# A change to a kernel

A Trainium2 kernel in Tile. Each change is traced through the code before it is run; then its result is given, and at the end why.

## The reference

~~~python
import math
import jax, jax.numpy as jnp
from jax import lax
import numpy as np
D_MODEL = 2048
BATCH = 1
SEQ = 512
DEPTH = 1
D_MIX = D_MODEL
ATTN_WIDTH = D_MIX // 2
CONV_WIDTH = D_MIX - ATTN_WIDTH
HEAD_DIM = 128
N_ATTN_HEADS = ATTN_WIDTH // HEAD_DIM
CONV_KERNEL = 31
Q_BLOCK = 128
RMS_EPS = 1e-6
LN_EPS = 1e-5
IN_SPLITS = [ATTN_WIDTH, 2 * ATTN_WIDTH, 3 * ATTN_WIDTH, 4 * ATTN_WIDTH,
             4 * ATTN_WIDTH + CONV_WIDTH, 4 * ATTN_WIDTH + 2 * CONV_WIDTH]
D_IN = 4 * ATTN_WIDTH + 3 * CONV_WIDTH
kernel_name = "hybrid_stickbreak_conformer_layer"
def _rmsnorm(x, g):
    xf = x.astype(jnp.float32)
    y = xf * lax.rsqrt(jnp.mean(xf * xf, axis=-1, keepdims=True) + RMS_EPS)
    return (y * g.astype(jnp.float32)).astype(x.dtype)
def _layernorm(x, g, b):
    xf = x.astype(jnp.float32)
    mu = jnp.mean(xf, axis=-1, keepdims=True)
    var = jnp.mean(jnp.square(xf - mu), axis=-1, keepdims=True)
    y = (xf - mu) * lax.rsqrt(var + LN_EPS)
    return (y * g.astype(jnp.float32) + b.astype(jnp.float32)).astype(x.dtype)
def _stick_breaking_attention(q, k, v):
    B, S, H, D = q.shape
    n_blk = S // Q_BLOCK
    scale = 1.0 / math.sqrt(D)
    kh = k.transpose(0, 2, 1, 3)
    vh = v.transpose(0, 2, 1, 3)
    qb = q.reshape(B, n_blk, Q_BLOCK, H, D).transpose(1, 0, 3, 2, 4)
    starts = jnp.arange(n_blk, dtype=jnp.int32) * Q_BLOCK
    key_pos = jnp.arange(S, dtype=jnp.int32)
    def one_block(args):
        qblk, t0 = args
        z = jnp.einsum('bhqd,bhkd->bhqk', qblk, kh,
                       preferred_element_type=jnp.float32) * scale
        q_pos = t0 + jnp.arange(Q_BLOCK, dtype=jnp.int32)
        causal = key_pos[None, :] < q_pos[:, None]
        log_1m_beta = jnp.where(causal, -jax.nn.softplus(z), 0.0)
        suffix = lax.cumsum(log_1m_beta, axis=3, reverse=True) - log_1m_beta
        log_a = jax.nn.log_sigmoid(z) + suffix
        a = jnp.where(causal, jnp.exp(log_a), 0.0).astype(vh.dtype)
        o = jnp.einsum('bhqk,bhkd->bhqd', a, vh, preferred_element_type=jnp.float32)
        return o.astype(vh.dtype)
    out = lax.map(one_block, (qb, starts))
    return out.transpose(1, 0, 3, 2, 4).reshape(B, S, H * D)
def _conformer_conv(u, g_glu, conv_w, conv_b, ln_g, ln_b, w_pw2, b_pw2):
    h = u * jax.nn.sigmoid(g_glu)
    C = h.shape[-1]
    h = lax.conv_general_dilated(
        h, conv_w.astype(h.dtype), window_strides=(1,),
        padding=[(CONV_KERNEL - 1, 0)],
        dimension_numbers=('NWC', 'WIO', 'NWC'),
        feature_group_count=C) + conv_b
    h = _layernorm(h, ln_g, ln_b)
    h = jax.nn.silu(h)
    return h @ w_pw2 + b_pw2
def setup_inputs(seed: int = 0) -> dict:
    key = jax.random.key(seed)
    ks = jax.random.split(key, 11)
    x = jax.random.normal(ks[0], (BATCH, SEQ, D_MODEL), jnp.float32)
    g_pre = 1.0 + 0.02 * jax.random.normal(ks[1], (D_MODEL,), jnp.float32)
    w_in = jax.random.normal(ks[2], (D_MODEL, D_IN), jnp.float32) * D_MODEL ** -0.5
    conv_w = jax.random.normal(ks[3], (CONV_KERNEL, 1, CONV_WIDTH), jnp.float32) * CONV_KERNEL ** -0.5
    conv_b = 0.02 * jax.random.normal(ks[4], (CONV_WIDTH,), jnp.float32)
    ln_g = 1.0 + 0.02 * jax.random.normal(ks[5], (CONV_WIDTH,), jnp.float32)
    ln_b = 0.02 * jax.random.normal(ks[6], (CONV_WIDTH,), jnp.float32)
    w_pw2 = jax.random.normal(ks[7], (CONV_WIDTH, CONV_WIDTH), jnp.float32) * CONV_WIDTH ** -0.5
    b_pw2 = 0.02 * jax.random.normal(ks[8], (CONV_WIDTH,), jnp.float32)
    w_out = jax.random.normal(ks[9], (D_MIX, D_MODEL), jnp.float32) * D_MIX ** -0.5
    g_post = 1.0 + 0.02 * jax.random.normal(ks[10], (D_MODEL,), jnp.float32)
    return {"x": x, "g_pre": g_pre, "w_in": w_in, "conv_w": conv_w, "conv_b": conv_b,
            "ln_g": ln_g, "ln_b": ln_b, "w_pw2": w_pw2, "b_pw2": b_pw2,
            "w_out": w_out, "g_post": g_post}
def reference(x, g_pre, w_in, conv_w, conv_b, ln_g, ln_b, w_pw2, b_pw2, w_out, g_post):
    B, S, _ = x.shape
    for _layer in range(DEPTH):
        h = _rmsnorm(x, g_pre)
        proj = h @ w_in
        q, k, v, z_att, u, g_glu, z_conv = jnp.split(proj, IN_SPLITS, axis=-1)
        q = q.reshape(B, S, N_ATTN_HEADS, HEAD_DIM)
        k = k.reshape(B, S, N_ATTN_HEADS, HEAD_DIM)
        v = v.reshape(B, S, N_ATTN_HEADS, HEAD_DIM)
        y_att = _stick_breaking_attention(q, k, v) * jax.nn.silu(z_att)
        y_conv = _conformer_conv(u, g_glu, conv_w, conv_b, ln_g, ln_b,
                                 w_pw2, b_pw2) * jax.nn.silu(z_conv)
        y = jnp.concatenate([y_att, y_conv], axis=-1) @ w_out
        x = x + _rmsnorm(y, g_post)
    return x
_drawn_inputs = setup_inputs
def setup_inputs(seed=0):
    import zlib
    import numpy as np
    out = dict(_drawn_inputs(seed))
    spreads = {}
    factors = {'conv_b': 2.804, 'ln_g': 4.752, 'ln_b': 5.604, 'b_pw2': 3.722, 'g_post': 4.055}
    for name, (base, spread) in spreads.items():
        noise = np.random.default_rng([zlib.crc32(name.encode()), seed]).standard_normal(out[name].shape)
        drawn = base * np.exp(spread * noise) if base else spread * noise
        out[name] = __import__('jax').numpy.asarray(drawn.astype(out[name].dtype))
    for name, factor in factors.items():
        out[name] = (out[name] * factor).astype(out[name].dtype)
    return out
~~~

## The kernel

This version passes the check below. Parts that the changes do not touch are left out, as marked.

~~~python
import math
from collections import deque
from contextlib import ExitStack, nullcontext
from functools import partial
import concourse.bass as bass
import concourse.tile as tile
from concourse import mybir
from concourse._compat import with_exitstack
from concourse.masks import make_identity
F32 = mybir.dt.float32
F32R = mybir.dt.float32r
AF = mybir.ActivationFunctionType
ALU = mybir.AluOpType
P = 128
S = 512
D = 2048
KT = D // P
NT = S // P
WID = 1024
CT = WID // P
NH = 8
TAPS = 31
RMS_EPS = 1e-6
LN_EPS = 1e-5
QK_SCALE = 1.0 / math.sqrt(128.0)
LN_EXP = "natural_log_exp_and_others"
C_Q, C_K, C_V, C_ZA, C_U, C_G, C_ZC = (i * WID for i in range(7))
Z_OFF = {3: 0, 2: 512, 0: 896, 1: 1024}
A_OFF = {0: 0, 1: 512, 3: 896, 2: 1024}
ZW = 1280
SOFTMAX_TICKS, SPLIT_TICKS = 4, 2
LATER = 300
SUMS_FROM = 18
# ... lines 34 to 49 left out
):
# ... lines 51 to 53 left out
    const = ctx.enter_context(tc.tile_pool(name="const", bufs=1))
    act8 = ctx.enter_context(tc.tile_pool(name="act8", bufs=8))
    raws = ctx.enter_context(tc.tile_pool(name="raws", bufs=2))
    his = ctx.enter_context(tc.tile_pool(name="his", bufs=2))
    los = ctx.enter_context(tc.tile_pool(name="los", bufs=2))
    t2p = ctx.enter_context(tc.tile_pool(name="t2p", bufs=32))
    small = ctx.enter_context(tc.tile_pool(name="small", bufs=4))
    dram = ctx.enter_context(tc.tile_pool(name="dram", bufs=1, space=bass.MemoryType.DRAM))
    mmp = ctx.enter_context(tc.tile_pool(name="mmp", bufs=4, space=bass.MemoryType.PSUM))
    start, conv_stack = ExitStack(), ExitStack()
    hgp = conv_stack.enter_context(tc.tile_pool(name="hgp", bufs=2))
    trp = start.enter_context(tc.tile_pool(name="trp", bufs=4, space=bass.MemoryType.PSUM))
    early = start.enter_context(tc.tile_pool(name="early", bufs=1))
    att = ExitStack()
    def t2(name, dt=F32):
        return t2p.tile([P, S], dt, tag="t2", name=name)
    def late(name, dt=F32):
        return late_pool.tile([P, S], dt, tag="late", name=name)
    def mm(name):
        return mmp.tile([P, S], F32, tag="mm", name=name)
    def f32(ap):
        return ap.bitcast(F32)
    def split(hi, lo, src, scale=None):
        if scale is None:
            nc.scalar.activation(hi, src, AF.Copy)
            nc.vector.tensor_tensor(out=lo, in0=src, in1=f32(hi), op=ALU.subtract)
        else:
            nc.scalar.activation(hi, src, AF.Copy, scale=scale)
            nc.vector.scalar_tensor_tensor(
                out=lo, in0=src, scalar=scale, in1=f32(hi), op0=ALU.mult, op1=ALU.subtract
            )
    def rsqrt_table(y, v):
        nc.scalar.activation(y, v, AF.Ln)
        nc.scalar.activation(y, y, AF.Exp, scale=-0.5)
    def rsqrt_step(y, v, t):
        if v.shape[1] == 1:
            nc.vector.scalar_tensor_tensor(
                out=t, in0=y, scalar=v, in1=y, op0=ALU.mult, op1=ALU.mult
            )
        else:
            nc.vector.tensor_tensor(out=t, in0=y, in1=y, op=ALU.mult)
            nc.vector.tensor_tensor(out=t, in0=t, in1=v, op=ALU.mult)
        nc.vector.tensor_scalar(out=t, in0=t, scalar1=-0.5, scalar2=1.5, op0=ALU.mult, op1=ALU.add)
        nc.vector.tensor_tensor(out=y, in0=y, in1=t, op=ALU.mult)
    def rsqrt(y, v, t):
        rsqrt_table(y, v)
        rsqrt_step(y, v, t)
    nc.scalar.preload_act_table_set(LN_EXP)
    ident = const.tile([P, P], F32, name="ident")
    make_identity(nc, ident)
    mean_f = const.tile([P, 1], F32, name="mean_f")
    nc.gpsimd.memset(mean_f, 1.0 / WID)
    mean_w = const.tile([P, P], F32R, name="mean_w")
    nc.gpsimd.tensor_copy(mean_w, mean_f.to_broadcast([P, P]))
    xts = [[t2(f"x{m}_{j}") for j in range(4)] for m in range(NT)]
    def load_x(m, *js):
        for j in js:
            nc.sync.dma_start(xts[m][j], xf[m * P : (m + 1) * P, j * S : (j + 1) * S])
    h_hi = [act8.tile([P, 4, S], F32R, tag="act", name=f"h_hi{j}") for j in range(4)]
    h_lo = [act8.tile([P, 4, S], F32R, tag="act", name=f"h_lo{j}") for j in range(4)]
    g_ks = early.tile([12, P], F32, name="g_ks")
    g_col = const.tile([P, 12], F32, name="g_col")
    g_bc = {}
    def turn_g():
        ps = trp.tile([P, S], F32, tag="tr", name="g_col_ps")
        nc.tensor.transpose(ps[:, :12], g_ks, ident[:12, :12])
        nc.vector.tensor_copy(g_col, ps[:, :12])
    def load_g(j):
        g_bc[j] = t2(f"g_bc{j}")
        nc.sync.dma_start(g_bc[j], g_pre[j * S : (j + 1) * S].partition_broadcast(P))
    NV = TAPS + 4
    V_CB, V_LG, V_LB, V_PB = TAPS, TAPS + 1, TAPS + 2, TAPS + 3
    vec = const.tile([P, CT, NV], F32, name="vec")
    rows = []
    def load_vectors():
        for half in range(2):
            cs = slice(half * S, (half + 1) * S)
            rows.append(t2(f"rows{half}")[:NV])
            nc.sync.dma_start(rows[half][0:TAPS], conv_w.rearrange("k o c -> (k o) c")[:, cs])
            for i, src in ((V_CB, conv_b), (V_LG, ln_g), (V_LB, ln_b), (V_PB, b_pw2)):
                nc.sync.dma_start(rows[half][i : i + 1], src[None, cs])
    def turn_vectors():
        ps = mm("vec_ps")
        for c in range(CT):
            nc.tensor.transpose(
                ps[:, c * NV : (c + 1) * NV], rows[c // 4][:, c % 4 * P : (c % 4 + 1) * P],
                ident[:NV, :NV],
            )
        nc.vector.tensor_copy(
            vec, ps[:, : CT * NV].rearrange("p (c v) -> p c v", v=NV)
        )
    sums = [small.tile([P, 4], F32, tag="ss", name=f"ss{m}") for m in range(NT)]
    junk = {}
    def square(m, j, eng=None):
        total = sums[m][:, j : j + 1]
        if eng not in junk:
            junk[eng] = t2("junk")
        if eng is None:
            nc.scalar.activation(junk[eng], xts[m][j], AF.Square, accum_out=total)
        else:
            eng.tensor_tensor_reduce(
                out=junk[eng], in0=xts[m][j], in1=xts[m][j], scale=1.0, scalar=0.0,
                op0=ALU.mult, op1=ALU.add, accum_out=total,
            )
    roots = {}
    def root_sum(m):
        v = small.tile([P, 1], F32, tag="v", name=f"v{m}")
        y = small.tile([P, 1], F32, tag="y", name=f"y{m}")
        nc.vector.reduce_sum(out=v, in_=sums[m], axis=mybir.AxisListType.X)
        nc.vector.tensor_scalar(
            out=v, in0=v, scalar1=1.0 / D, scalar2=RMS_EPS, op0=ALU.mult, op1=ALU.add
        )
        roots[m] = y, v
    def root_table(m):
        rsqrt_table(*roots[m])
    def root(m):
        y, v = roots[m]
        rsqrt_step(y, v, small.tile([P, 1], F32, tag="t", name=f"t{m}"))
        return y
    def scale_x(m, j, y):
        xt = xts[m][j]
        nc.vector.scalar_tensor_tensor(
            out=xt, in0=xt, scalar=y, in1=g_bc[j], op0=ALU.mult, op1=ALU.mult
        )
    whole = early.tile([P, 4, S], F32, name="whole")
    raw_h = {(m, 0): whole[:, :, m * P : (m + 1) * P] for m in range(NT)}
    def turn_x(m, j):
        ps = trp.tile([P, S], F32, tag="tr", name=f"xT{m}_{j}")
# ... lines 182 to 186 left out
        hi, lo = h_hi[j][:, :, ms], h_lo[j][:, :, ms]
# ... lines 188 to 192 left out
        def first_lo():
            nc.vector.tensor_tensor(out=lo, in0=src, in1=f32(hi), op=ALU.subtract)
        def keep_raw():
            if j > 0:
                raw_h[m, j] = t2(f"xw{m}_{j}").rearrange("p (i t) -> p i t", i=4)
            if (m, j) == (0, 0):
                first_lo()
            nc.scalar.copy(raw_h[m, j], src)
        return keep_raw
    rbc, wide = [], []
    def widen_root(m):
        if m == 0:
            wide.append(t2("wide"))
        nc.vector.tensor_copy(
            wide[0][:, m * P : (m + 1) * P], roots[m][0].to_broadcast([P, P])
        )
    def broadcast_roots():
        ps = trp.tile([P, S], F32, tag="tr", name="r_ps")
        for m in range(NT):
            ms = slice(m * P, (m + 1) * P)
            nc.tensor.transpose(ps[:, ms], wide[0][:, ms], ident)
        rbc.append(t2("rbc"))
        nc.scalar.copy(rbc[0], ps)
    def norm_first():
        def norm(x, i, ts):
            nc.vector.scalar_tensor_tensor(
                out=x, in0=x, scalar=g_col[:, i : i + 1], in1=rbc[0][:, ts],
                op0=ALU.mult, op1=ALU.mult,
            )
        def by_tokens(j, m):
            x, ts = raw_h[m, j], slice(m * P, (m + 1) * P)
            for i in range(4):
                norm(x[:, i, :], 4 * j + i, ts)
            return h_hi[j][:, :, ts], h_lo[j][:, :, ts], x
        def by_channels(j, i):
            x = whole[:, i, :]
            norm(x, i, slice(0, S))
            return h_hi[j][:, i, :], h_lo[j][:, i, :], x
# ... lines 231 to 244 left out
    def stream(src, kn, name, ahead=2000):
        ahead = min(ahead, tc.cur_priority - floor[0])
        with tc.high_priority(offset=ahead) if ahead > 0 else nullcontext():
            raw, hi, lo = fetch(src, kn, name)
            split(hi, lo, raw)
        return hi, lo
    def fetch(src, kn, name):
        n = src.shape[1]
        raw = raws.tile([P, kn, n], F32, tag="raw", name=f"r_{name}")
        hi = his.tile([P, kn, n], F32R, tag="hi", name=f"h_{name}")
        lo = los.tile([P, kn, n], F32R, tag="lo", name=f"l_{name}")
        nc.sync.dma_start(raw, src.rearrange("(k p) c -> p k c", p=P))
        return raw, hi, lo
# ... lines 258 to 260 left out
        def __init__(self, load, units):
            self.load, self.units = load, units
    def mm3(ps, w, a, first, last):
        (wh, wl), (ah, al) = w, a
        nc.tensor.matmul(ps, wh, ah, start=first, stop=False)
        nc.tensor.matmul(ps, wh, al, start=False, stop=False)
        latest[0] = nc.tensor.matmul(ps, wl, ah, start=False, stop=last).ins
    def h_at(k, lo=0, hi=S):
        return h_hi[k // 4][:, k % 4, lo:hi], h_lo[k // 4][:, k % 4, lo:hi]
    def pair(c0, post, name):
        ps = {}
        def unit(half, i):
            def go(w):
# ... lines 274 to 277 left out
                for n in range(8):
                    k = n if c0 != C_U else (n + 4) % 8
                    mm3(
                        ps[i], (hi[:, k, cs], lo[:, k, cs]), h_at(half * 8 + k),
                        half == 0 and n == 0, half == 1 and n == 7,
                    )
                if half == 1:
                    post(i, ps[i])
            return go
        for half in range(2):
            src = w_in[half * 1024 : (half + 1) * 1024, c0 : c0 + 256]
            steps.append(Step(
                lambda src=src, half=half: stream(src, 8, f"{name}{half}"),
                [unit(half, 0), unit(half, 1)],
            ))
    bgq = deque()
    sig, conv = {}, {}
    def post_g(c):
        def post(i, ps):
            sig[c + i] = t2(f"sig{c + i}")
            nc.scalar.activation(sig[c + i], ps, AF.Sigmoid)
        return post
    def post_u(c):
        def post(i, ps):
            ct = c + i
            hg = hgp.tile([P, TAPS - 1 + S], F32, tag="hg", name=f"hg{ct}")
            nc.gpsimd.memset(hg[:, : TAPS - 1], 0.0)
            nc.vector.tensor_tensor(out=hg[:, TAPS - 1 :], in0=ps, in1=sig.pop(ct), op=ALU.mult)
            acc = t2(f"acc{ct}")
            conv[ct] = acc
            bgq.append(lambda: nc.vector.tensor_scalar(
                out=acc, in0=hg[:, 0:S], scalar1=vec[:, ct, 0:1],
                scalar2=vec[:, ct, V_CB : V_CB + 1], op0=ALU.mult, op1=ALU.add,
            ))
            for j in range(1, TAPS):
                bgq.append(lambda j=j: nc.vector.scalar_tensor_tensor(
                    out=acc, in0=hg[:, j : j + S], scalar=vec[:, ct, j : j + 1], in1=acc,
                    op0=ALU.mult, op1=ALU.add,
                ))
            bgq.append(lambda: add_to_sum(ct))
        return post
    s_hi, s_lo = {}, {}
    ln_sums = {}
    def add_to_sum(c):
        if c == 1:
            ln_sums[0] = t2("ln_sum")
            nc.gpsimd.tensor_tensor(out=ln_sums[0], in0=conv[0], in1=conv[1], op=ALU.add)
        elif c > 1:
            nc.gpsimd.tensor_tensor(out=ln_sums[0], in0=ln_sums[0], in1=conv[c], op=ALU.add)
    def mean_of(src, name):
        hi, lo = late(f"{name}_hi", F32R), late(f"{name}_lo", F32R)
        split(hi, lo, src)
        ps = mm(f"ln_{name}")
        nc.tensor.matmul(ps, mean_w, hi, start=True, stop=False)
        nc.tensor.matmul(ps, mean_w, lo, start=False, stop=True)
        return ps
    def layer_norm():
        mu = mean_of(ln_sums[0], "mu")
        yield
        sqs = [late(f"ln_sq{c}") for c in range(CT)]
        for c in range(CT):
            nc.vector.tensor_tensor(out=conv[c], in0=conv[c], in1=mu, op=ALU.subtract)
            nc.scalar.activation(sqs[c], conv[c], AF.Square)
            if c >= 2:
                eng = nc.gpsimd if c % 2 == 0 else nc.vector
                eng.tensor_tensor(out=sqs[c % 2], in0=sqs[c % 2], in1=sqs[c], op=ALU.add)
            yield
        nc.vector.tensor_tensor(out=sqs[0], in0=sqs[0], in1=sqs[1], op=ALU.add)
        var = mean_of(sqs[0], "var")
        v, y, t = late("ln_v"), late("ln_y"), late("ln_t")
        nc.vector.tensor_scalar_add(v, var, LN_EPS)
        tc.keep_in_program_order(nc.scalar.preload_act_table_set(LN_EXP))
        rsqrt(y, v, t)
        yield
        for c in range(CT):
            nc.vector.tensor_tensor(out=conv[c], in0=conv[c], in1=y, op=ALU.mult)
            nc.scalar.activation(
                conv[c], conv[c], AF.Silu, scale=vec[:, c, V_LG : V_LG + 1],
                bias=vec[:, c, V_LB : V_LB + 1],
            )
            yield
        for c in range(CT):
            s_hi[c], s_lo[c] = late(f"s_hi{c}", F32R), t2(f"s_lo{c}", F32R)
            split(s_hi[c], s_lo[c], conv[c])
            yield
    v_hi, v_lo, q_parts, k_parts, o_raw = {}, {}, {}, {}, {}
    heads_ready, ticks = deque(), [0]
    def g_src(kg):
        return w_in[kg * S : (kg + 1) * S, C_G : C_G + S]
    def rows_block(kg, m, ps, w, between=()):
        hi, lo = w
        parts = [h_at(kg * 4 + i, m * P, (m + 1) * P) for i in range(4)]
        for i, (a, _) in enumerate(parts):
            nc.tensor.matmul(ps, a, hi[:, i, :], start=kg + i == 0, stop=False, skip_group_check=True)
            nc.tensor.matmul(ps, a, lo[:, i, :], start=False, stop=False, skip_group_check=True)
            if i == 0:
                for f in between:
                    f()
        for i, (_, a) in enumerate(parts):
            last = kg == 3 and i == 3
            latest[0] = nc.tensor.matmul(
                ps, a, hi[:, i, :], start=False, stop=last, skip_group_check=True
            ).ins
    def v_keep(chunk, m, src):
        a, b = t2(f"v_hi{chunk}_{m}", F32R), t2(f"v_lo{chunk}_{m}", F32R)
        v_hi[chunk, m], v_lo[chunk, m] = a, b
        split(a, b, src)
    SUMS = {5: ((0, 0), (0, 1)), 6: (5, (1, 1)), 4: (6, (1, 0)), 7: ((0, 1), (1, 1))}
    PLAIN = {1: (0, 0), 3: (1, 1), 2: (1, 0)}
    def plan_sums(name, fresh, pairs, block):
        made, todo = {}, deque()
        def take_up(q, p, kg):
            return nc.gpsimd.dma_start(made[q, p, kg], block(*SUMS[q][1], p, kg), accum_op=ALU.add)
        def begin(q, p, kg):
            base = SUMS[q][0]
            made[q, p, kg] = dram.tile([P, 4, S], F32, name=f"{name}{q}{p}{kg}")
            return nc.gpsimd.dma_start(
                made[q, p, kg],
                made[base, p, kg] if isinstance(base, int) else block(*base, p, kg),
            )
        for q in fresh:
            for f in (begin, take_up):
                for p in range(pairs):
                    for kg in range(2):
                        todo.append(partial(f, q, p, kg))
        grown = {SUMS[q][0]: q for q in (6, 4) if q not in fresh}
        def loaded_sum(q, p, kg, queue):
            if q in grown:
                made[grown[q], p, kg] = made[q, p, kg]
                queue.append(partial(take_up, grown[q], p, kg))
        return made, todo, loaded_sum
    def sum_next(todo):
        if todo:
            tc.add_manual_dep(
                todo.popleft()().ins, latest[0].name,
                mybir.DependencyInfo(mybir.DependencyClass.Sync, mybir.DependencyReason.DATA),
                reason="not before its step",
            )
    V_ORDER = (5, 1, 2, 6, 3, 7, 4)
    def v_w(r, c, p, kg):
        rows_ = slice((r * 2 + kg) * S, (r * 2 + kg + 1) * S)
        return w_in[rows_, C_V + c * S : C_V + (c + 1) * S].rearrange("(k p) c -> p k c", p=P)
    v_sum, v_sumq, v_loaded = plan_sums("vs", (5, 7), 1, v_w)
    v_form, v_ps, v_part = {}, {}, {}
    kept_form = {
        q: dram.tile([P, CT, S // 2], F32, name=f"kept{q}") for q in (5, 6, 3, 7)
    }
    def as_blocks(t):
        return t.rearrange("p (i t) -> p i t", i=4)
    def early_form(name):
        return as_blocks(early.tile([P, S], F32R, tag="form", bufs=7, name=name))
# ... lines 429 to 458 left out
    def v_stationary(q, k, i):
        if q in (1, 2, 4):
            t = (2 if q == 4 else 0) + i
            return h_at(k if q == 1 else 8 + k, t * P, (t + 1) * P)
        hi, lo = v_form[q, i, k // 4]
        return hi[:, k % 4, :], lo[:, k % 4, :]
    def v_done(q, i):
        ps = v_ps[q, i]
# ... lines 467 to 485 left out
    def v_load(q, kg):
        name = f"v{q}{kg}"
        ahead = min(2000, tc.cur_priority - floor[0])
        with tc.high_priority(offset=ahead):
            raw = raws.tile([P, 4, S], F32, tag="raw", name=f"r_{name}")
            hi = his.tile([P, 4, S], F32R, tag="hi", name=f"h_{name}")
            lo = los.tile([P, 4, S], F32R, tag="lo", name=f"l_{name}")
# ... lines 493 to 500 left out
    def v_unit(q, kg, i):
        def go(w):
            hi, lo = w
            if q == 2 and kg == 0:
                v_ps[q, i] = trp.tile([P, S], F32, tag="tr", name=f"vc{i}")
# ... lines 506 to 523 left out
    def values():
        for q in V_ORDER:
            for kg in range(2):
                steps.append(Step(
                    lambda q=q, kg=kg: v_load(q, kg), [v_unit(q, kg, 0), v_unit(q, kg, 1)]
                ))
    def post_q(h):
        def post(i, ps):
            a, b = t2(f"q_hi{h + i}", F32R), t2(f"q_lo{h + i}", F32R)
            q_parts[h + i] = a, b
            split(a, b, ps, scale=QK_SCALE)
        return post
    def post_k(h):
        def post(i, ps):
            a, b = t2(f"k_hi{h + i}", F32R), t2(f"k_lo{h + i}", F32R)
            k_parts[h + i] = a, b
            split(a, b, ps)
            heads_ready.append((h + i, ticks[0] + 2))
        return post
    def keep_past(t):
        for b in range(NT):
            o = Z_OFF[b] + b * P
            blk = t[:, o : o + P]
            nc.gpsimd.affine_select(
                out=blk, in_=blk, compare_op=ALU.is_gt, fill=0.0, base=0,
                pattern=[[-1, P]], channel_multiplier=1,
            )
    def attend(h):
        (qh, ql), (kh, kl) = q_parts.pop(h), k_parts.pop(h)
        chunk, hs = h // 4, slice((h % 4) * P, (h % 4 + 1) * P)
        z = zp.tile([P, 3 * S], F32, tag="z", name=f"z{h}")
# ... lines 555 to 559 left out
        t1 = attp.tile([P, ZW], F32, tag="t1", name=f"t1_{h}")
        t3 = attp.tile([P, ZW], F32, tag="t3", name=f"t3_{h}")
# ... lines 562 to 570 left out
        for b in range(NT):
            sl = slice(Z_OFF[b], Z_OFF[b] + (b + 1) * P)
            src = t1[:, sl][:, ::-1]
            nc.vector.tensor_tensor_scan(
# ... lines 575 to 579 left out
        keep_past(t3)
        yield
        aps = zp.tile([P, 3 * S], F32, tag="z", name=f"aT{h}")
        for sb in range(NT):
            for b in range(sb, NT):
                o = A_OFF[sb] + (b - sb) * P
                i = Z_OFF[b] + sb * P
                nc.tensor.transpose(aps[:, o : o + P], t3[:, i : i + P], ident)
        ah = attp.tile([P, ZW], F32R, tag="ah", name=f"ah{h}")
        al = attp.tile([P, ZW], F32R, tag="al", name=f"al{h}")
        split(ah, al, aps[:, :ZW])
        yield
        o_ps = op.tile([P, S], F32, tag="o", name=f"o_ps{h}")
        for sb in range(NT):
            w = (NT - sb) * P
            asl = slice(A_OFF[sb], A_OFF[sb] + w)
            mm3(o_ps[:, sb * P :], (v_hi[chunk, sb][:, hs], v_lo[chunk, sb][:, hs]),
                (ah[:, asl], al[:, asl]), sb == 0, sb == NT - 1)
        o_raw[h] = t2(f"o{h}")
        nc.scalar.copy(o_raw[h], o_ps)
        yield
    def attention():
        while True:
            while not heads_ready or ticks[0] < max(heads_ready[0][1], 2 * n_att + 1):
                yield
            h = heads_ready.popleft()[0]
            stages = attend(h)
            for wait in (SOFTMAX_TICKS, SPLIT_TICKS, 0):
                next(stages)
                for _ in range(wait):
                    yield
    Z_ORDER = [(q, which) for q in (1, 5, 2, 6, 3, 7, 4) for which in "ac"]
    Z_FORMS = {(1, "c"): (5, 0, 1), (2, "a"): (6, 0, 0), (6, "c"): (3, 2, 0), (3, "a"): (7, 0, 1)}
    Z_PLACE = {1: (0, 0), 2: (2, 0), 4: (2, 1), 5: (0, 1), 6: (0, 0), 3: (2, 0), 7: (0, 1)}
    z_cols = {"a": C_ZA, "c": C_ZC}
    z_sum, z_loaded, zsumq, zgrow = {}, {}, deque(), deque()
    z_ps, z_nat, turns = {}, {}, deque()
    z_units = [0]
    szc = {}
    def z_w(which):
        def block(r, c, p, kg):
            rows_ = slice((r * 2 + kg) * S, (r * 2 + kg + 1) * S)
            c0 = z_cols[which] + c * S
            return w_in[rows_, c0 : c0 + S].rearrange("(k p) c -> p k c", p=P)
        return block
    for which in "ac":
        z_sum[which], todo, z_loaded[which] = plan_sums(f"z{which}", (5, 7), 1, z_w(which))
        zsumq.extend(todo)
    def load_form(q, j0, half):
        raw = raws.tile([P, CT, S // 2], F32, tag="raw", name=f"r_form{q}")
        nc.sync.dma_start(raw, kept_form[q])
        ts = slice(half * (S // 2), (half + 1) * (S // 2))
        for j in range(2):
            split(h_hi[j0 + j][:, :, ts], h_lo[j0 + j][:, :, ts], raw[:, 4 * j : 4 * j + 4, :])
    def z_load(q, which, kg):
        name = f"z{which}{q}{kg}"
        ahead = min(2000, tc.cur_priority - floor[0])
        with tc.high_priority(offset=ahead):
            if kg == 0 and (q, which) in Z_FORMS:
                load_form(*Z_FORMS[q, which])
            raw = raws.tile([P, 4, S], F32, tag="raw", name=f"r_{name}")
            hi = his.tile([P, 4, S], F32R, tag="hi", name=f"h_{name}")
            lo = los.tile([P, 4, S], F32R, tag="lo", name=f"l_{name}")
            nc.sync.dma_start(
                raw, z_w(which)(*PLAIN[q], 0, kg) if q in PLAIN else z_sum[which][q, 0, kg]
            )
            split(hi, lo, raw)
        z_loaded[which](q, 0, kg, zgrow)
        return hi, lo
    def z_bank(q, which, i):
        name = f"z{which}{q}{i}"
        if q in (7, 4):
            return z_ps[6, which, i]
        if q == 6:
            return op2.tile([P, S], F32, tag="o2", name=name)
        return mm(name)
    def z_done(q, which, i):
        ps = z_ps[q, which, i]
        tt = nc.vector.tensor_tensor
        def nat(n):
            return z_nat[n, which, i]
        if q in (1, 2, 5, 6):
            z_nat[q, which, i] = t2(f"zn{which}{q}{i}")
        if q == 1:
            nc.scalar.copy(nat(1), ps)
        elif q == 2:
            tt(out=nat(2), in0=ps, in1=nat(1), op=ALU.add)
        elif q == 5:
            tt(out=nat(5), in0=ps, in1=nat(1), op=ALU.subtract)
        elif q == 6:
            tt(out=nat(6), in0=nat(5), in1=ps, op=ALU.subtract)
        elif q == 3:
            tt(out=nat(6), in0=ps, in1=nat(6), op=ALU.add)
        elif q == 7:
            tt(out=nat(5), in0=nat(5), in1=ps, op=ALU.subtract)
        else:
            tt(out=nat(1), in0=ps, in1=nat(1), op=ALU.add)
        if i == 1 and q in (2, 3, 7, 4):
            base = {2: 2, 3: 6, 7: 5, 4: 1}[q]
            col, half = {2: (0, 0), 3: (1, 0), 7: (1, 1), 4: (0, 1)}[q]
            for c2 in range(2):
                turns.append((z_units[0] + 2, which, base, c2, 2 * col + c2, half))
    def turn_z():
        if not turns or turns[0][0] > z_units[0]:
            return
        _, which, base, c2, pr, half = turns.popleft()
        ps = mm(f"zT{which}{pr}{half}")
        for c in range(2):
            for i in range(2):
                nc.tensor.transpose(
                    ps[:, c * 256 + i * P : c * 256 + (i + 1) * P],
                    z_nat[base, which, i][:, (2 * c2 + c) * P : (2 * c2 + c + 1) * P], ident,
                )
        sz = t2(f"sz{which}{pr}{half}")
        nc.scalar.activation(sz, ps, AF.Silu)
        sz = sz.rearrange("p (c t) -> p c t", c=2)
        if which == "c":
            szc[pr, half] = sz
            return
        ts = slice(half * 256, (half + 1) * 256)
        for c in range(2):
            o = o_raw[2 * pr + c][:, ts]
            nc.gpsimd.tensor_tensor(out=o, in0=o, in1=sz[:, c, :], op=ALU.mult)
    def z_unit(q, which, kg, i):
        def go(w):
# ... lines 705 to 707 left out
            ps = z_ps[q, which, i]
            j0, half = Z_PLACE[q]
            for k in range(4):
                t0 = half * 256 + i * P
                ah, al = h_at(4 * (j0 + kg) + k, t0, t0 + P)
                st, en = q not in (7, 4) and kg + k == 0, kg == 1 and k == 3
                nc.tensor.matmul(ps, ah, hi[:, k, :], start=st, stop=False, skip_group_check=True)
                nc.tensor.matmul(ps, ah, lo[:, k, :], start=False, stop=False, skip_group_check=True)
                latest[0] = nc.tensor.matmul(
                    ps, al, hi[:, k, :], start=False, stop=en, skip_group_check=True
                ).ins
            if kg == 1:
                with tc.high_priority(offset=LATER):
                    z_done(q, which, i)
        return go
    def gates():
        for q, which in Z_ORDER:
            for kg in range(2):
                steps.append(Step(
                    lambda q=q, which=which, kg=kg: z_load(q, which, kg),
                    [z_unit(q, which, kg, 0), z_unit(q, which, kg, 1)],
                ))
    def pointwise(t):
        def unit(i):
            def go(w):
                hi, lo = w
                c = 2 * t + i
                ps = mm(f"pw{c}")
                cs = slice(i * P, (i + 1) * P)
                for k in range(CT):
                    mm3(ps, (hi[:, k, cs], lo[:, k, cs]), (s_hi[k], s_lo[k]), k == 0, k == CT - 1)
                for half in range(2):
                    yc = szc[c // 2, half][:, c % 2, :]
                    nc.vector.scalar_tensor_tensor(
                        out=yc, in0=ps[:, half * 256 : (half + 1) * 256],
                        scalar=vec[:, c, V_PB : V_PB + 1], in1=yc, op0=ALU.add, op1=ALU.mult,
                    )
            return go
        src = w_pw2[:, t * 256 : (t + 1) * 256]
        steps.append(Step(lambda: stream(src, 8, f"pw{t}"), [unit(0), unit(1)]))
    HT = S // 2
    form = {}
    partial_form = []
    def y_raw(k, half):
        if k < CT:
            return o_raw[k][:, half * HT : (half + 1) * HT]
        return szc[(k - CT) // 2, half][:, k % 2, :]
    def make_form(q):
        hi = act8.tile([P, CT, HT], F32R, tag="act", name=f"f_hi{q}")
        lo = act8.tile([P, CT, HT], F32R, tag="act", name=f"f_lo{q}")
        form[q] = hi, lo
        tt = nc.vector.tensor_tensor
        plain = {1: (0, 0), 2: (CT, 0), 4: (CT, 1)}
        if q in plain:
            k0, half = plain[q]
            for k in range(CT):
                split(hi[:, k], lo[:, k], y_raw(k0 + k, half))
            return
        if q in (5, 7):
            partial_form[:] = [
                t2(f"form{q}_{j}").rearrange("p (i t) -> p i t", i=2) for j in range(4)
            ]
        for k in range(CT):
            f = partial_form[k // 2][:, k % 2]
            if q == 5:
                tt(out=f, in0=y_raw(k, 1), in1=y_raw(CT + k, 1), op=ALU.subtract)
            elif q == 6:
                tt(out=f, in0=f, in1=y_raw(k, 0), op=ALU.subtract)
            elif q == 3:
                tt(out=f, in0=f, in1=y_raw(CT + k, 0), op=ALU.add)
            else:
                tt(out=f, in0=y_raw(k, 0), in1=y_raw(k, 1), op=ALU.subtract)
            if k % 2:
                j = k // 2
                split(hi[:, k - 1 : k + 1], lo[:, k - 1 : k + 1], partial_form[j])
    yg, xr, gp = {}, {}, {}
    ssy = const.tile([P, NT, 4], F32, name="ssy")
    def load_final():
        for e in range(4):
            gp[e] = fin.tile([P, S], F32, tag="gp", bufs=4, name=f"gp{e}")
            nc.sync.dma_start(gp[e], g_post[e * S : (e + 1) * S].partition_broadcast(P))
    def load_residual(m):
        xr[m] = act8.tile([P, 4, S], F32, tag="act", name=f"xr{m}")
        nc.sync.dma_start(xr[m], xf[m * P : (m + 1) * P, :].rearrange("t (e c) -> t e c", e=4))
    ORDER = (1, 5, 6, 3, 2, 7, 4)
    def w_block(r, c, p, kg):
        rows = slice((r * 2 + kg) * S, (r * 2 + kg + 1) * S)
        cols = slice((2 * p + c) * S, (2 * p + c + 1) * S)
        return w_out[rows, cols].rearrange("(k p) c -> p k c", p=P)
# ... lines 797 to 799 left out
    def parts(name):
        turn[0] += 1
        if turn[0] % 3 == 0:
            return (
                fin.tile([P, 4, S], F32R, tag="hi", bufs=1, name=f"h_{name}"),
                fin.tile([P, 4, S], F32R, tag="lo", bufs=1, name=f"l_{name}"),
            )
        return (
            his.tile([P, 4, S], F32R, tag="hi", name=f"h_{name}"),
            los.tile([P, 4, S], F32R, tag="lo", name=f"l_{name}"),
        )
    def load_w(q, p, kg):
# ... lines 812 to 816 left out
        with tc.high_priority(offset=ahead):
            raw = raws.tile([P, 4, S], F32, tag="raw", name=f"r_{name}")
# ... lines 819 to 824 left out
    def keep(tag, m, e, name):
        yg[m, e] = t2(f"{name}{m}_{e}")
        return yg[m, e]
    def square_sum(m, e, src):
        junk = fin.tile([P, S], F32, tag="junk", bufs=1, name=f"jy{m}_{e}")
        nc.scalar.activation(junk, src, AF.Square, accum_out=ssy[:, m, e : e + 1])
# ... lines 831 to 867 left out
    def done(m, e):
        square_sum(m, e, yg[m, e])
        nc.vector.tensor_tensor(out=yg[m, e], in0=yg[m, e], in1=gp[e], op=ALU.mult)
    def bank(q, p, i):
        which = {1: "a", 6: "a", 7: "a", 4: "a", 5: "b", 3: "b", 2: "c"}[q]
        if q in (1, 2, 5):
            pool, tag = (mmp, "mm") if q == 1 else (op2, "o2")
            banks[which, p, i] = pool.tile([P, S], F32, tag=tag, name=f"{which}{p}{i}")
        return banks[which, p, i]
# ... lines 877 to 895 left out
        def bank_of(q, p, i):
            which = {1: "a", 6: "a", 7: "a", 4: "a", 5: "b", 3: "b", 2: "c"}[q]
            return banks[which, p, i]
# ... lines 899 to 905 left out
                        def half(i):
                            def go(w):
                                run(held[0], 1, 0, i)
                                run(w, 1, 1, i)
                            return go
# ... lines 911 to 920 left out
    def sum_most(m):
        v = const.tile([P, 1], F32, name=f"fv{m}")
        nc.vector.tensor_tensor(out=v, in0=ssy[:, m, 0:1], in1=ssy[:, m, 1:2], op=ALU.add)
        nc.vector.tensor_tensor(out=v, in0=v, in1=ssy[:, m, 3:4], op=ALU.add)
        nc.vector.tensor_scalar(
            out=v, in0=v, scalar1=1.0 / D, scalar2=RMS_EPS, op0=ALU.mult, op1=ALU.add
        )
        most[m] = v
    def finish(m, left, scaled):
        v = most[m]
        y = small.tile([P, 1], F32, tag="y", name=f"fy{m}")
        t = small.tile([P, 1], F32, tag="t", name=f"ft{m}")
        nc.vector.scalar_tensor_tensor(
            out=v, in0=ssy[:, m, left : left + 1], scalar=1.0 / D, in1=v, op0=ALU.mult, op1=ALU.add
        )
        scaled()
        rsqrt(y, v, t)
        rows = slice(m * P, (m + 1) * P)
        if m == 3:
            pieces = [(0, 0, S), (1, 0, S), (3, 0, S), (2, 0, S // 2), (2, S // 2, S)]
            for n, (e, a, b) in enumerate(pieces):
                o = xr[m][:, e, a:b]
                nc.vector.scalar_tensor_tensor(
                    out=o, in0=yg[m, e][:, a:b], scalar=y, in1=o, op0=ALU.mult, op1=ALU.add
                )
                eng = nc.scalar if n % 2 else nc.sync
                eng.dma_start(of[rows, e * S + a : e * S + b], o)
            return
        for e in range(4):
            o = xr[m][:, e, :]
            if e in (1, 3):
                nc.scalar.mul(yg[m, e], yg[m, e], y)
                nc.gpsimd.tensor_tensor(out=o, in0=yg[m, e], in1=o, op=ALU.add)
            else:
                nc.vector.scalar_tensor_tensor(
                    out=o, in0=yg[m, e], scalar=y, in1=o, op0=ALU.mult, op1=ALU.add
                )
            nc.sync.dma_start(of[rows, e * S : (e + 1) * S], o)
    def heads(t):
        pair(C_Q + t * 256, post_q(2 * t), f"q{t}")
        pair(C_K + t * 256, post_k(2 * t), f"k{t}")
    def conv_in(t):
        if t > 1:
            pair(C_G + t * 256, post_g(2 * t), f"g{t}")
        pair(C_U + t * 256, post_u(2 * t), f"u{t}")
    conv_in(0)
    heads(0)
    n_v = len(steps)
    values()
    n_att = len(steps)
    conv_in(1)
    heads(1)
    conv_in(2)
    heads(2)
    conv_in(3)
    heads(3)
    n_gates = len(steps)
    gates()
    n_norm = n_gates + 12
    n_in = len(steps)
    for t in (2, 3, 0, 1):
        pointwise(t)
    n_pw = len(steps)
    for q in ORDER:
        product(q)
    ctx.enter_context(tc.manual_schedule(engines={mybir.EngineType.PE}))
    ps0 = [mm(f"gn{m}") for m in range(NT)]
    with tc.manual_schedule(engines={mybir.EngineType.DVE, mybir.EngineType.Activation}):
        w0 = {}
        def load_w0(kg, eng=nc.sync):
            if kg not in w0:
                w0[kg] = (
                    raws.tile([P, 4, S], F32, tag="raw", name=f"r_gn{kg}"),
                    his.tile([P, 4, S], F32R, tag="hi", name=f"h_gn{kg}"),
                    los.tile([P, 4, S], F32R, tag="lo", name=f"l_gn{kg}"),
                )
            eng.dma_start(w0[kg][0], g_src(kg).rearrange("(k p) c -> p k c", p=P))
        def load_w0_rows(i):
            if 0 not in w0:
                w0[0] = (
                    raws.tile([P, 4, S], F32, tag="raw", name="r_gn0"),
                    his.tile([P, 4, S], F32R, tag="hi", name="h_gn0"),
                    los.tile([P, 4, S], F32R, tag="lo", name="l_gn0"),
                )
            nc.sync.dma_start(w0[0][0][:, i], g_src(0)[i * P : (i + 1) * P, :])
        def part(kg, i):
            raw, hi, lo = w0[kg]
            k = kg * 4 + i
            split(hi[:, i], lo[:, i], raw[:, i], g_col[:, k : k + 1] if kg < 3 else None)
        g_nat = {}
        def keep_rows(m):
            g_nat[m] = t2(f"g_nat{m}")
            nc.scalar.copy(g_nat[m], ps0[m])
        def scale_up(m):
            nc.scalar.mul(ps0[m], ps0[m], roots[m][0])
# ... lines 1016 to 1030 left out
        idle = trp.tile([P, S], F32, tag="tr", name="idle")
        def idle_products(count):
            for i in range(count):
                nc.tensor.matmul(idle[:, :P], mean_w, mean_w, start=True, stop=True)
# ... lines 1035 to 1039 left out
        def turn_block(n):
            kg, m = blocks[n]
            keeps[n] = turn_x(m, kg)
        def scale_block(n):
            kg, m = blocks[n]
            scale_x(m, kg, roots[m][0])
        dve = nc.vector
        def do(f, *args):
            return partial(f, *args)
# ... lines 1049 to 1092 left out
        for n, (kg, m) in enumerate(blocks):
# ... lines 1094 to 1103 left out
        for _ in range(4):
            next(first)
        loaded[1] = steps[1].load()
        for _ in first:
            pass
        floor[0] = tc.cur_priority
    def turn_gates():
        ps = [trp.tile([P, S], F32, tag="tr", name=f"gT{c}") for c in range(4)]
        for m in range(NT):
            for c in range(4):
                nc.tensor.transpose(
                    ps[c][:, m * P : (m + 1) * P], g_nat[m][:, c * P : (c + 1) * P], ident
                )
        for c in range(4):
            sig[c] = t2(f"sig{c}")
            nc.scalar.activation(sig[c], ps[c], AF.Sigmoid)
    turn_gates()
    heads_run = attention()
    def background(count, later):
        for _ in range(count):
            if bgq:
                tc.cur_priority += later
                bgq.popleft()()
                tc.cur_priority -= later
    for n, step in enumerate(steps):
        if n == n_v - 2:
            with tc.high_priority(offset=LATER):
                make_v_form(5)
        if n == n_att:
            start.close()
            zp = att.enter_context(tc.tile_pool(name="zp", bufs=1, space=bass.MemoryType.PSUM))
            op = att.enter_context(tc.tile_pool(name="op", bufs=1, space=bass.MemoryType.PSUM))
            attp = att.enter_context(tc.tile_pool(name="attp", bufs=1))
        if n == n_norm:
            att.close()
            conv_stack.close()
            op2 = ctx.enter_context(
                tc.tile_pool(name="op2", bufs=4, space=bass.MemoryType.PSUM)
            )
            late_stack = ExitStack()
            late_pool = late_stack.enter_context(tc.tile_pool(name="late", bufs=11))
            ln = layer_norm()
            bgq.extend([lambda: next(ln, None)] * (3 * CT + 3))
        if n == n_pw - 1:
            make_form(ORDER[0])
        if n == n_pw:
            late_stack.close()
            fin = ctx.enter_context(tc.tile_pool(name="fin", bufs=1))
            load_final()
        if n >= SUMS_FROM:
            sum_next(zsumq or sumq)
            if n_att <= n < n_gates and n % 2 == 0:
                sum_next(zsumq or sumq)
        if n + 1 < len(steps) and n + 1 not in loaded:
            loaded[n + 1] = steps[n + 1].load()
        w = loaded.pop(n)
        for unit in step.units:
# ... lines 1161 to 1163 left out
            sum_next(zgrow)
            if n == 0 and unit is step.units[0]:
                turn_vectors()
            if n >= n_gates:
                z_units[0] += 1
            if n >= n_norm:
                turn_z()
            if n == n_norm and unit is step.units[0]:
                assert not heads_ready and len(o_raw) == NH
            if n < n_norm and (n < n_gates or z_units[0] % 3):
                ticks[0] += 1
                next(heads_run)
                background(1 if n_v <= n < n_att else 4, LATER)
            else:
                background(1 if n < n_in else 2, 0)
_INS = ["x", "g_pre", "w_in", "conv_w", "conv_b", "ln_g", "ln_b", "w_pw2", "b_pw2", "w_out", "g_post"]
_OUTS = [((1, 512, 2048), "float32")]
def kernel(**inputs):
    import numpy as _np
    import concourse.bacc as _bacc
    import concourse.tile as _tile
    from concourse import mybir as _mybir
    from concourse.bass_utils import run_bass_kernel_spmd as _run
    nc = _bacc.Bacc("TRN2", target_bir_lowering=False, num_devices=1)
    arrays, args = {}, []
    for name in _INS:
        a = _np.ascontiguousarray(inputs[name])
        arrays[f"in_{name}_dram"] = a
        args.append(nc.dram_tensor(f"in_{name}_dram", a.shape, _mybir.dt.from_np(a.dtype), kind="ExternalInput").ap())
    for i, (shape, dtype) in enumerate(_OUTS):
        dt = _mybir.dt.from_np(_np.dtype(dtype))
        args.append(nc.dram_tensor(f"out_{i}_dram", shape, dt, kind="ExternalOutput").ap())
    with _tile.TileContext(nc) as tc:
        hybrid_layer(tc, *args)
    r = _run(nc, [arrays], core_ids=[0])
    got = tuple(r.results[0][f"out_{i}_dram"] for i in range(len(_OUTS)))
    return got[0]
~~~

## The check

Each version is built for the chip and then run in the instruction-level simulator with its race detector on. The run must end, and the outputs must be finite and agree with the reference within bounds. A version can fail by a data race, a semaphore race, a deadlock, NaN or inf, wrong values, a read of memory that it has not written, or a refusal by the build. The simulator fills memory that was never written with NaN and refuses most reads of bytes that still belong to an earlier tile. Tile gives a tile its slot at its first write; tiles of one tag take their slots in the order in which the code first writes them, while other ready work may be reordered; a deadlock over slots is found when the kernel is built.

## Change 1, to the kernel above

~~~diff
--- before.py
+++ after.py
@@ -327,12 +327,17 @@
     def mean_of(src, name):
         hi, lo = late(f"{name}_hi", F32R), late(f"{name}_lo", F32R)
         split(hi, lo, src)
-        ps = mm(f"ln_{name}")
-        nc.tensor.matmul(ps, mean_w, hi, start=True, stop=False)
-        nc.tensor.matmul(ps, mean_w, lo, start=False, stop=True)
-        return ps
+        def finish():
+            ps = op2.tile([P, S], F32, tag="o2", name=f"ln_{name}")
+            nc.tensor.matmul(ps, mean_w, hi, start=True, stop=False)
+            nc.tensor.matmul(ps, mean_w, lo, start=False, stop=True)
+            return ps
+        return finish
     def layer_norm():
         mu = mean_of(ln_sums[0], "mu")
+        for _ in range(3):
+            yield
+        mu = mu()
         yield
         sqs = [late(f"ln_sq{c}") for c in range(CT)]
         for c in range(CT):
@@ -344,6 +349,9 @@
             yield
         nc.vector.tensor_tensor(out=sqs[0], in0=sqs[0], in1=sqs[1], op=ALU.add)
         var = mean_of(sqs[0], "var")
+        for _ in range(5):
+            yield
+        var = var()
         v, y, t = late("ln_v"), late("ln_y"), late("ln_t")
         nc.vector.tensor_scalar_add(v, var, LN_EPS)
         tc.keep_in_program_order(nc.scalar.preload_act_table_set(LN_EXP))
@@ -609,7 +617,9 @@
                 for _ in range(wait):
                     yield
     Z_ORDER = [(q, which) for q in (1, 5, 2, 6, 3, 7, 4) for which in "ac"]
-    Z_FORMS = {(1, "c"): (5, 0, 1), (2, "a"): (6, 0, 0), (6, "c"): (3, 2, 0), (3, "a"): (7, 0, 1)}
+    Z_FORMS = {
+        (1, "a", 1): (5, 0, 1), (5, "a", 1): (6, 0, 0), (6, "a", 1): (3, 2, 0), (6, "c", 1): (7, 0, 1),
+    }
     Z_PLACE = {1: (0, 0), 2: (2, 0), 4: (2, 1), 5: (0, 1), 6: (0, 0), 3: (2, 0), 7: (0, 1)}
     z_cols = {"a": C_ZA, "c": C_ZC}
     z_sum, z_loaded, zsumq, zgrow = {}, {}, deque(), deque()
@@ -626,17 +636,16 @@
         z_sum[which], todo, z_loaded[which] = plan_sums(f"z{which}", (5, 7), 1, z_w(which))
         zsumq.extend(todo)
     def load_form(q, j0, half):
-        raw = raws.tile([P, CT, S // 2], F32, tag="raw", name=f"r_form{q}")
-        nc.sync.dma_start(raw, kept_form[q])
-        ts = slice(half * (S // 2), (half + 1) * (S // 2))
-        for j in range(2):
-            split(h_hi[j0 + j][:, :, ts], h_lo[j0 + j][:, :, ts], raw[:, 4 * j : 4 * j + 4, :])
+        for n in range(4):
+            raw = t2(f"r_form{q}{n}").rearrange("p (k t) -> p k t", k=2)
+            nc.sync.dma_start(raw, kept_form[q][:, 2 * n : 2 * n + 2, :])
+            j, ks = j0 + n // 2, slice(n % 2 * 2, n % 2 * 2 + 2)
+            ts = slice(half * (S // 2), (half + 1) * (S // 2))
+            split(h_hi[j][:, ks, ts], h_lo[j][:, ks, ts], raw)
     def z_load(q, which, kg):
         name = f"z{which}{q}{kg}"
         ahead = min(2000, tc.cur_priority - floor[0])
         with tc.high_priority(offset=ahead):
-            if kg == 0 and (q, which) in Z_FORMS:
-                load_form(*Z_FORMS[q, which])
             raw = raws.tile([P, 4, S], F32, tag="raw", name=f"r_{name}")
             hi = his.tile([P, 4, S], F32R, tag="hi", name=f"h_{name}")
             lo = los.tile([P, 4, S], F32R, tag="lo", name=f"l_{name}")
@@ -645,12 +654,15 @@
             )
             split(hi, lo, raw)
         z_loaded[which](q, 0, kg, zgrow)
+        if (q, which, kg) in Z_FORMS:
+            with tc.high_priority(offset=LATER):
+                load_form(*Z_FORMS[q, which, kg])
         return hi, lo
     def z_bank(q, which, i):
         name = f"z{which}{q}{i}"
         if q in (7, 4):
             return z_ps[6, which, i]
-        if q == 6:
+        if q == 3:
             return op2.tile([P, S], F32, tag="o2", name=name)
         return mm(name)
     def z_done(q, which, i):
@@ -683,7 +695,7 @@
         if not turns or turns[0][0] > z_units[0]:
             return
         _, which, base, c2, pr, half = turns.popleft()
-        ps = mm(f"zT{which}{pr}{half}")
+        ps = op2.tile([P, S], F32, tag="o2", name=f"zT{which}{pr}{half}")
         for c in range(2):
             for i in range(2):
                 nc.tensor.transpose(
@@ -976,7 +988,7 @@
     heads(3)
     n_gates = len(steps)
     gates()
-    n_norm = n_gates + 12
+    n_norm = n_gates + 16
     n_in = len(steps)
     for t in (2, 3, 0, 1):
         pointwise(t)
@@ -1143,7 +1155,7 @@
             late_stack = ExitStack()
             late_pool = late_stack.enter_context(tc.tile_pool(name="late", bufs=11))
             ln = layer_norm()
-            bgq.extend([lambda: next(ln, None)] * (3 * CT + 3))
+            bgq.extend([lambda: next(ln, None)] * (3 * CT + 11))
         if n == n_pw - 1:
             make_form(ORDER[0])
         if n == n_pw:
@@ -1170,12 +1182,12 @@
                 turn_z()
             if n == n_norm and unit is step.units[0]:
                 assert not heads_ready and len(o_raw) == NH
-            if n < n_norm and (n < n_gates or z_units[0] % 3):
+            if n < n_norm and (n < n_gates or z_units[0] % 2):
                 ticks[0] += 1
                 next(heads_run)
                 background(1 if n_v <= n < n_att else 4, LATER)
             else:
-                background(1 if n < n_in else 2, 0)
+                background(2, 0)
 _INS = ["x", "g_pre", "w_in", "conv_w", "conv_b", "ln_g", "ln_b", "w_pw2", "b_pw2", "w_out", "g_post"]
 _OUTS = [((1, 512, 2048), "float32")]
 def kernel(**inputs):
~~~

### Trace

1. Hunks, in order.
 - `mean_of`: splits into two `late` tiles, returns `finish`, which takes an `op2`/`o2` bank instead of `mm`.
 - `layer_norm`: 3 added yields before `mu()`, 5 before `var()`.
 - `Z_FORMS`: keys gain `kg`; forms 5, 6, 3, 7 load at other steps.
 - `load_form`: four `t2` tiles instead of one `raw`.
 - `z_load`: the form load follows the weight load.
 - `z_bank`: q=3 takes `op2`, q=6 takes `mm`.
 - `turn_z`: bank from `op2`.
 - `n_norm`: +12 becomes +16.
 - Pop count: 27 becomes 35.
 - Loop: attention ticks on odd `z_units`; otherwise `background(2, 0)`.

2. Generator counts. Before, the yields were 1 + 8 + 1 + 8 + 8 = 26, plus a final call, 27 = `3 * CT + 3`. Now there are 8 more, 35 = `3 * CT + 11`. From step +16 to +27 there are 24 units with 2 pops each, so 48 pops. Pop p falls in unit 32 + ceil(p/2), so pop 34 (the last `s_hi`) is in unit 49. Pointwise starts at unit 57. Its `s_hi[k]`, `s_lo[k]` exist.

3. Does attention finish before `assert not heads_ready and len(o_raw) == NH`? From `n_att` to `n_gates` there are 22 steps, 44 units. Each head takes 4 + 2 ticks. `post_k` for heads 6 and 7 runs in units 43 and 44, ready at ticks 44 and 45. Head 6 starts at tick 44, ends at 50; head 7 ends at 56. Gate unit u (odd) is tick 44 + (u+1)/2: tick 50 is u=11, tick 54 is u=19, tick 56 is u=23. `n_norm` begins at u=33. The assertion holds.

4. Conv background. Each channel queues 32 entries. Conv 6 and 7 are queued at units 35 and 36; 40 are popped by unit 44, leaving 24. The gates pop 4 and 2 alternately, so they drain at about u=8, before the norm is queued. `conv[7]` gets its first write in unit 43.

5. Form indices. `kept_form[q][:, 2n:2n+2, :]` is [P, 2, 256], and a `t2` tile viewed with k=2 is the same. n=3 gives j = j0+1, ks = 2:4, which is k = 6, 7 of the form. n=0 gives j0, 0:2. All eight k are written.

6. Is a form written over data still wanted? A load for step n+1 is coded at the start of step n.
 - Form 5 goes to tiles 0, 1, tokens 256–511, at gate step 0; the last projection readers are in `heads(3)`, and q=1 reads tokens 0–255.
 - Form 6 goes to (0, 0) at step 4, after q=1 c (steps 2, 3); q=6 reads it from step 12.
 - Form 3 goes to (2, 0) at step 12, after q=2 c (step 11); q=3 starts at 16.
 - Form 7 goes to (0, 1) at step 14, after q=5 c (step 7); q=7 starts at 20.
 q=4 needs (2, 1), which nothing overwrites. Tile orders each write after the earlier coded reads.

7. mm banks. The four banks of q=6 (units 25, 26, 29, 30) stay open through q=7 and q=4. Does anything else ask for `mm` in that span? q=3, turns and both means now use `op2`. `pointwise` asks after q=4's `z_done`. `st` is false for 7 and 4, so they add to q=6's sums; per the Trainium skill's PSUM page, a starting matmul in the same bank clears the bits, and none is issued there. The mid-group reads by `z_done` are ordered by Tile. PSUM total: 4 + 4 banks, as `att` (3+1) is closed before `op2` opens.

8. t2 slots, 32 in all. At the start of the gates: v chunk 1 is 8, conv 8, `ln_sum` 1, o 6, q/k of head 7 are 4: 27, head 6's q/k being released by its z matmuls. Form 5's four are transient. zn1 adds 4 by u=8: 31. Form 6's tiles then cycle through one free slot: each needs only its DMA and `split`, whose target's readers precede it on TensorE. No cycle.

9. u=11: `zn5a0` makes 32, and `o_raw[6]` would be the 33rd. Can it get a slot? Head 7's z matmuls follow o_ps6 on TensorE; they need the z bank, freed by head 6's `split(ah, al, ...)`, not the o6 copy. They release 4 q/k tiles. Then o6 is written: 29. The rest of zn5 brings 32 at u=16.

10. u=19: `zn2a0` is the 33rd. The releasing work is head 7's o matmuls in u=23, which free 8 v tiles. Does TensorE reach them with `zn2a0` unwritten? Between lie q=2 a and c, with 4 mm banks taken over from q=5, whose `z_done` all fit. Head 7's transposes use zp; the o bank is free once o6 is copied. Nothing that TensorE issues up to there waits for a t2 slot or a fifth mm bank, so the matmuls run and the queue clears. After u=24: conv 8, ln 1, o 8, zn 12 = 29.

11. Form 3 fits 3 free slots; `zn6a` gives 31; form 7 cycles through one; `zn6c0` gives 32; `zn6c1` (u=32) is the 33rd. Pop 1 splits `ln_sums[0]` into `late` tiles without TensorE and frees one. If that is slow, the turns free two (next step).

12. op2 at the start, in TensorE order: z3a0, T1 (u=33), z3a1, T2 (u=34), then `mu()` at pop 4. T1's Silu wants a t2 slot when all 32 are taken. T1 and T2 both read `zn2a`, and with four banks T2 can be issued without any evacuation. After T2 both zn2a tiles are free, so `sz` is written, T1's bank is freed, and `mu()` proceeds. `mu()` does not precede T2 here: pop 4 falls after u=34's `turn_z`.

13. Later trips. `mu`'s bank is held until pop 12 (u=38). T3 needs T2's or z3a0's bank; the a-type `sz` tiles are freed by the GpSimd multiplies. T4 frees zn2c: conv 8, o 8, zn 12, szc 2 = 30. T5 and T6 reach 32 and free zn6a. `var()` is at pop 18, u=41, with q=3's banks drained at u=39, 40. From there live tiles fall; each `s_lo` comes with a conv release. The last turns (u=57, 58) give half 1 of pairs 0 and 1, used by pointwise t=0, 1 from u=61; t=2, 3 use q=3 and q=7 results.

14. `late`, 11 slots: mu_hi, mu_lo, eight squares, var_hi make 11; var_lo needs a mu slot, freed by matmuls already needed for the squares. `ln_v`, `ln_y`, `ln_t` follow squares that are summed and freed. Closed.

15. Values. z algebra is untouched; the means use `start=True` then `stop=True` in an own bank. Operands: transposes and matmuls write PSUM, ScalarE reads it, GpSimd touches only SBUF. The omitted lines of z_unit (705–707) are presumed nothing about here.

16. Weighing. The riskiest place is the t2 queue together with op2 around units 32–34, closed by T2 being issued with four banks; the second is `zn2a0` at u=19, closed by head 7's o matmuls needing neither. No race, unwritten read or index fault was found. The forecast is a pass, with a slot deadlock as the remaining risk.

Verdict before the run: it passes the check (chance of passing: 86 in 100).

### Result

The version passed the check.

## Why change 1 passed

A near version gave wrong values:

~~~text
output 0 (1, 512, 2048): relative error 8.572e-01 (under 2e-2 is asked for); farthest at (0, 19, 665): -9.164199829101562 for 10.51900863647461
~~~

From that version to this one (the hunks that bear on the fault; 7 others are left out):

~~~diff
--- before.py
+++ after.py
@@ -611,5 +619,5 @@
     Z_ORDER = [(q, which) for q in (1, 5, 2, 6, 3, 7, 4) for which in "ac"]
     Z_FORMS = {
-        (1, "a", 1): (5, 0, 1), (5, "a", 0): (6, 0, 0), (6, "a", 1): (3, 2, 0), (6, "c", 1): (7, 0, 1),
+        (1, "a", 1): (5, 0, 1), (5, "a", 1): (6, 0, 0), (6, "a", 1): (3, 2, 0), (6, "c", 1): (7, 0, 1),
     }
     Z_PLACE = {1: (0, 0), 2: (2, 0), 4: (2, 1), 5: (0, 1), 6: (0, 0), 3: (2, 0), 7: (0, 1)}
~~~

The most fragile place is the in-place reuse of `h_hi`/`h_lo` by the forms. `steps[n + 1].load()` runs before the units of step n, so a form attached to step n+1 is coded ahead of step n's reads. Form 6 has the entry `(6, 0, 0)`: `load_form` writes tiles 0 and 1, tokens 0 to 255. The product q=1 reads the same tokens through `Z_PLACE[1] = (0, 0)`, tile 0 at kg 0 and tile 1 at kg 1. Its last readers are gate step 3 (c, kg 1).

With the key `(5, "a", 1)` the form belongs to gate step 5 and is coded at the start of step 4, after those readers. The near version's `(5, "a", 0)` belongs to step 4 and is coded at the start of step 3. Tile then orders step 3's matmuls behind the overwrite, so they multiply form 6 in tile 1 instead of h. No race arises, only finite wrong sums. `z_nat[1, "c", i]` feeds q=2, 5 and 4, and q=6 through q=5, so the whole convolution gate is spoiled; the relative error 8.572e-01 fits. The message names only the output, and the 7 other hunks are not printed, so it is not shown here that none of them adds to the error. The deciding rule comes from the code's load order, together with Tile keeping coded order between conflicting accesses.

On a chip. No chip run of this version is shown, and a pass in the simulator leaves that open.

The trace in hindsight. Step 6 decided it: "a load for step n+1 is coded at the start of step n", then "Form 6 goes to (0, 0) at step 4, after q=1 c (steps 2, 3)". That is exactly the near version's fault. The recounts agree: 26 yields and a 27th call, 35 pops, 22 steps and 44 units, head 7 ending at u=23, 24 queue entries left, the 33rd `t2` tile at u=19 and u=32, `mu()` in u=34 and `var()` in u=41. The result settles the doubt about slot deadlock around `t2` and `op2`. Step 7 assumed that a bank is taken at kg 0, which stands in left-out lines of `z_unit`; the unit numbers of the turns rest on the left-out call of the unit coming before `z_units[0] += 1`.

To carry over. When a load that overwrites a tile in place moves to another step of a loop that loads one step ahead, list the last readers of both tiles it writes, and check that they are coded before the load's call, which comes one step before the step it is named for.
